# A change to a kernel

A Trainium2 kernel in raw Bass. Each change is traced through the code before it is run; then its result is given, and at the end why.

## The inputs

From the reference program:

~~~python
D_MODEL = 2048
BATCH = 1
SEQ = 256
DEPTH = 2
GRID_W = 64
CTX_LEN = 256
HEAD_DIM = 128
A_Q_HEADS = 8
A_KV_HEADS = 2
B_Q_HEADS = 8
B_KV_HEADS = 2
WINDOW = 128
ATTN_BLOCK = 128
ROPE_THETA = 10000.0
AXIS_DIM = HEAD_DIM // 2
Q_WIDTH = (A_Q_HEADS + B_Q_HEADS) * HEAD_DIM
KV_WIDTH = (A_KV_HEADS + B_KV_HEADS) * HEAD_DIM
ATTN_IN_WIDTH = Q_WIDTH + 2 * KV_WIDTH
HYENA_ORDER = 2
HYENA_IN_WIDTH = (HYENA_ORDER + 1) * D_MODEL
SHORT_CONV = 3
FILTER_EMB = 33
FILTER_HIDDEN = 64
DECAY_TARGET = 1e-2
FAST_DECAY_PCT = 0.3
SLOW_DECAY_PCT = 1.5
MAX_DECAY = math.log(DECAY_TARGET) / FAST_DECAY_PCT
MIN_DECAY = math.log(DECAY_TARGET) / SLOW_DECAY_PCT
D_FF = 4 * D_MODEL
N_MOD = 6
N_ATTN_LAYERS = (DEPTH + 1) // 2
N_HYENA_LAYERS = DEPTH // 2
EPS = 1e-6
kernel_name = 'hybrid_swa_axial_hyena_dit_block'
_drawn_inputs = setup_inputs
def setup_inputs(seed: int = 0) -> dict:
    key = jax.random.key(seed)
    ks = iter(jax.random.split(key, 40))
    def nrm(shape, scale):
        return scale * jax.random.normal(next(ks), shape, jnp.float32)
    D = D_MODEL
    NA = N_ATTN_LAYERS
    NH = N_HYENA_LAYERS
    return {
        'x': nrm((BATCH, SEQ, D), 1.0),
        'c': nrm((BATCH, D), 1.0),
        'ctx': nrm((BATCH, CTX_LEN, D), 1.0),
        'c_ctx': nrm((D,), 1.0),
        'mod_w': nrm((DEPTH, D, N_MOD * D), 0.5 * D ** -0.5),
        'mod_b': nrm((DEPTH, N_MOD * D), 0.01),
        'norm_mix_g': 1.0 + nrm((DEPTH, D), 0.02),
        'norm_mlp_g': 1.0 + nrm((DEPTH, D), 0.02),
        'attn_w_in': nrm((NA, D, ATTN_IN_WIDTH), D ** -0.5),
        'attn_w_out': nrm((NA, Q_WIDTH, D), Q_WIDTH ** -0.5),
        'attn_sink': nrm((NA, A_Q_HEADS), 1.0),
        'attn_q_norm': 1.0 + nrm((NA, HEAD_DIM), 0.02),
        'attn_k_norm': 1.0 + nrm((NA, HEAD_DIM), 0.02),
        'hy_w_in': nrm((NH, D, HYENA_IN_WIDTH), D ** -0.5),
        'hy_b_in': nrm((NH, HYENA_IN_WIDTH), 0.01),
        'hy_conv_w': nrm((NH, SHORT_CONV, HYENA_IN_WIDTH), SHORT_CONV ** -0.5),
        'hy_conv_b': nrm((NH, HYENA_IN_WIDTH), 0.01),
        'hy_f_w1': nrm((NH, FILTER_EMB, FILTER_HIDDEN), FILTER_EMB ** -0.5),
        'hy_f_b1': nrm((NH, FILTER_HIDDEN), 0.1),
        'hy_f_freq1': 1.0 + nrm((NH, FILTER_HIDDEN), 0.02),
        'hy_f_w2': nrm((NH, FILTER_HIDDEN, FILTER_HIDDEN), FILTER_HIDDEN ** -0.5),
        'hy_f_b2': nrm((NH, FILTER_HIDDEN), 0.1),
        'hy_f_freq2': 1.0 + nrm((NH, FILTER_HIDDEN), 0.02),
        'hy_f_w3': nrm((NH, FILTER_HIDDEN, HYENA_ORDER * D), FILTER_HIDDEN ** -0.5),
        'hy_skip': nrm((NH, HYENA_ORDER, D), 0.5),
        'hy_w_out': nrm((NH, D, D), D ** -0.5),
        'hy_b_out': nrm((NH, D), 0.01),
        'mlp_w1': nrm((DEPTH, D, D_FF), D ** -0.5),
        'mlp_w2': nrm((DEPTH, D_FF, D), D_FF ** -0.5),
        'final_g': 1.0 + nrm((D,), 0.02),
    }
def setup_inputs(seed=0):
    import zlib
    import numpy as np
    out = dict(_drawn_inputs(seed))
    spreads = {}
    factors = {'norm_mix_g': 2.884,
     'norm_mlp_g': 4.523,
     'attn_sink': 64.0,
     'attn_q_norm': 8.0,
     'attn_k_norm': 8.0,
     'hy_b_in': 12.164,
     'hy_conv_b': 12.977,
     'hy_f_freq1': 4.704,
     'hy_f_freq2': 5.087,
     'hy_b_out': 200.0,
     'final_g': 24.79}
    for name, (base, spread) in spreads.items():
        noise = np.random.default_rng([zlib.crc32(name.encode()), seed]).standard_normal(out[name].shape)
        drawn = base * np.exp(spread * noise) if base else spread * noise
        out[name] = jnp.asarray(drawn.astype(out[name].dtype))
    for name, factor in factors.items():
        out[name] = (out[name] * factor).astype(out[name].dtype)
    return out
~~~

## The kernel

This version passes the check below. Parts that the changes do not touch are left out, as marked.

~~~python
import math
from contextlib import ExitStack
import numpy as np
import concourse.bass as bass
from concourse import mybir
P = 128
D = 2048
TOK = 256
KB = D // P
D_FF = 4 * D
GRID_W = 64
HEAD = 128
THETA = 10000.0
WINDOW = 128
EPS = 1e-6
# ... lines 16 to 21 left out
HID = 64
# ... lines 23 to 25 left out
NFREQ = 256
N_MOD = 6
UNIT_KB = 4
UNIT_COLS = 256
SLAB = 1024
# ... lines 31 to 36 stand in the diff
F32R = mybir.dt.float32r
ACT = mybir.ActivationFunctionType
ALU = mybir.AluOpType
AX = mybir.AxisListType
ds = bass.ds
VECS = {}
_at = 0
for _name, _n in (("c", KB), ("c_ctx", KB), ("mod_b", 2 * N_MOD * KB), ("mix_g", 2 * KB), ("mlp_g", 2 * KB),
# ... lines 45 to 49 left out
IDENT, SWAP, N_CONST = 0, P, 2 * P
COS, SIN, MASK, N_ROPE = 0, TOK, 2 * TOK, 2 * TOK + 2 * P
NO_SINK = -1e30
def constants():
    f32 = np.float32
    ident = np.eye(P, dtype=f32)
# ... lines 56 to 68 left out
    const = np.concatenate([ident, swap], 1)
# ... lines 70 to 84 left out
    deltas = np.abs(np.linspace(MIN_DECAY, MAX_DECAY, D))
    decay = np.exp(-offs[:, None] * deltas[None])[mirrored].reshape(2, P, 4, 512).transpose(2, 1, 0, 3)
    return {k: np.ascontiguousarray(v, dtype=f32) for k, v in
            (("const", const), ("rope", rope), ("fwd", fwd), ("back", back), ("feats", feats), ("decay", decay))}
def build(nc, a):
    stack = ExitStack()
    def sem(name):
        return stack.enter_context(nc.semaphore(name))
    def sb(name, shape, dt=F32, scope=None):
        return (scope or stack).enter_context(nc.sbuf_tensor(name, shape, dt))
    with stack:
# ... lines 96 to 98 left out
        mod = sb("mod", [P, 2 * N_MOD * KB])
        mod_ctx = sb("mod_ctx", [P, 2 * KB])
        silu = sb("silu", [P, 2 * KB])
        gain = sb("gain", [P, 2 * KB])
        gate_bias = sb("gate_bias", [P, KB])
        ones = sb("ones", [P, 1])
        mod_part = sb("mod_part", [P, 2, SLAB // P])
# ... lines 106 to 110 left out
        tok_sum, tok_rs = sb("tok_sum", [P, 4]), sb("tok_rs", [P, 4])
        tap_sums = sb("tap_sums", [P, 2 * KB])
# ... lines 113 to 118 left out
        acc = sb("acc", [P, 2, SLAB])
# ... lines 120 to 124 left out
        plain_taps = sum_sb[:].rearrange("p a b t -> p a (b t)")
        with ExitStack() as early:
            s = early
            hid_a, hid_k, hid_1 = (sb(n, [HID, TOK], scope=s) for n in ("hid_a", "hid_k", "hid_1"))
            hid_2 = sb("hid_2", [HID, TOK], scope=s)
            f_w = sb("f_w", [HID, 2 * HID + 4], scope=s)
            feats = sb("feats", [FILTER_EMB, TOK], scope=s)
            w3 = sb("w3", [HID, 2, 2, 512], scope=s)
            decay = sb("decay", [P, 2, 2, 512], scope=s)
            taps = sb("taps", [P, 2, 2, 512], scope=s)
            start_part = sb("start_part", [P, 2, 4 * SLAB // P], scope=s)
            spec = sb("spec", [P, 4, 512], scope=s)
            acc_odd = sb("acc_odd", [P, 2, SLAB], scope=s)
            rows = sb("rows", [2, SLAB], scope=s)
            sum_sq = sb("sum_sq", [P, 4, 2 * TOK], scope=s)
            fwd0 = sb("fwd0", [P, 2 * NFREQ], scope=s)
        lat = sb("lat", [P, KB, 2 * TOK], F32R)
        alt = sb("alt", [P, KB, 2 * TOK], F32R)
        with ExitStack() as s:
            hm = sb("hm", [P, 2, 4, TOK], scope=s)
            sq = sb("sq", [P, 2, 4, TOK], scope=s)
            xc = sb("xc", [P, KB, TOK], scope=s)
# ... lines 147 to 161 left out
        ps = stack.enter_context(nc.psum_tensor("ps", [P, 8, 512], F32))
        ps_all = ps[:].rearrange("p b n -> p (b n)")
        spec_dram = nc.dram_tensor("spec_dram", (8, P, 4, 512), F32, kind="Internal").ap()
        ident = const[:, IDENT:IDENT + P]
# ... lines 166 to 168 left out
        def vec(name, i=0, n=1):
            return vecs[:, ds(VECS[name] + i, n)]
        in_const, in_vecs, in_x, in_ctx = sem("in_const"), sem("in_vecs"), sem("in_x"), sem("in_ctx")
# ... lines 172 to 174 left out
        in_w3 = [sem("in_w3_0"), sem("in_w3_1")]
        in_decay = [sem("in_decay_0"), sem("in_decay_1")]
# ... lines 177 to 179 left out
        units_done = sem("units_done")
        lo_copied, psum_free = sem("lo_copied"), sem("psum_free")
        slabs_used, acc_ready = sem("slabs_used"), sem("acc_ready")
        start_landed = [sem(f"start_landed{j}") for j in range(START_RING)]
        start_free = [sem(f"start_free{j}") for j in range(START_RING)]
# ... lines 185 to 191 stand in the diff
        gains, normed, norm_hi, norm_ready = sem("gains"), sem("normed"), sem("norm_hi"), sem("norm_ready")
        spread, modulated, scaled = sem("spread"), sem("modulated"), sem("scaled")
        x_hi_added = sem("x_hi_added")
        squared, hidden_hi, hidden_ready = sem("squared"), sem("hidden_hi"), sem("hidden_ready")
        centred, tapped = sem("centred"), sem("tapped")
        hid_mm, hid_v, hid_sin = sem("hid_mm"), sem("hid_v"), sem("hid_sin")
        taps_mm, taps_plain, taps_ready = sem("taps_mm"), sem("taps_plain"), sem("taps_ready")
        spec_mm, spec_copied, spec_stored = sem("spec_mm"), sem("spec_copied"), sem("spec_stored")
# ... lines 200 to 228 left out
        half = SLAB // P
# ... lines 230 to 244 left out
        def sp_iter(e, T, w, row, col, i, sl, filters={}, k=None):
            for n in range(8):
                e.wait_ge(split_ready, 8 * T + n - 3)
                src = w[ds(row + (n % 4) * UNIT_KB * P, UNIT_KB * P), ds(col + (n // 4) * UNIT_COLS, UNIT_COLS)]
# ... lines 249 to 255 left out
        def sp_filter(e, s_):
            e.wait_ge(spec_v, 12 * s_ + 6)
            e.dma_start(h_spec[:], spec_dram[ds(s_, 1)].rearrange("a p f c -> (a p) f c")).then_inc(h_landed, 16)
        def value_unit(buf, n):
            return buf[:, n % RING].rearrange("p (k a) n -> p k (a n)", k=2)
        def sp_values(e, T, w, col, sl):
            for n in range(8):
                e.wait_ge(split_ready, 8 * T + n - 3)
                src = w[2 * n * P:2 * (n + 1) * P, col:col + 4 * HEAD]
# ... lines 265 to 268 left out
        def start_slot(j):
            j %= START_RING
            return slab[:, j] if j < RING else raw[:, j - RING].rearrange("p k n -> p (k n)")
# ... lines 272 to 336 left out
        def pe_close(e, sl_count, fin, bank, halves=(0, 1)):
# ... lines 338 to 371 left out
                ins = e.tensor_tensor(mod[:, ds(at, half)], mod_part[:, h], vec("mod_b", at, half), ALU.add)
# ... lines 373 to 377 left out
                ins = e.tensor_tensor(mod[:, ds(at, half)], ps[:, bank, h * half:(h + 1) * half], vec("mod_b", at, half),
                                      ALU.add)
# ... lines 380 to 507 left out
        def act_iter(e, T, prev, cur, ctx={}, stats=None, after_unit=None, start=0):
# ... lines 509 to 616 left out
        def dve_enter(e, T, prev, k, r, norm, before=None, behind=None, finish=None):
# ... lines 618 to 641 left out
        def dve_rsqrt(e, r, sums, n, scale, eps, out, *waits, temps=(rs_a, rs_r, rs_y, rs_t)):
            for w in waits:
                e.wait_ge(*w)
            A, R, Y, Tm = (t[:, 0:n] for t in temps)
            e.tensor_scalar(A, sums, scale, eps, ALU.mult, ALU.add).then_inc(rs_v, 1)
            e.wait_ge(rs_v, 6 * r + 1)
            e.reciprocal(R, A).then_inc(rs_v, 1)
            e.wait_ge(rs_root, r + 1)
            e.tensor_tensor(Tm, Y, Y, ALU.mult).then_inc(rs_v, 1)
            e.wait_ge(rs_v, 6 * r + 3)
            e.tensor_tensor(Tm, Tm, A, ALU.mult).then_inc(rs_v, 1)
            e.wait_ge(rs_v, 6 * r + 4)
            e.tensor_scalar(Tm, Tm, -0.5, 1.5, ALU.mult, ALU.add).then_inc(rs_v, 1)
            e.wait_ge(rs_v, 6 * r + 5)
            e.tensor_tensor(out, Y, Tm, ALU.mult).then_inc(rs_v, 1)
            e.wait_ge(rs_v, 6 * r + 6)
        def act_root(e, r, n, temps=(rs_a, rs_r, rs_y, rs_t)):
            e.wait_ge(rs_v, 6 * r + 2)
            e.activation(temps[2][:, 0:n], temps[1][:, 0:n], ACT.Sqrt).then_inc(rs_root, 1)
# ... lines 661 to 665 left out
        def dve_normalise(e, k, src, gains_ap, shift_ap, dst, c):
            if c == 0:
                e.wait_ge(spread, max(k, 1))
            if k == 1:
                e.wait_ge(norm_ready, 4 + c)
            elif c >= 2:
                e.wait_ge(norm_ready, 4 * k + c - 1)
            e.tensor_tensor(norm_part(k, c), src[:, ds(4 * c, 4), :], factors(k),
                            ALU.mult).then_inc(normed, 1)
        def dve_norm_lo(e, k, src, gains_ap, shift_ap, dst, c):
            e.wait_ge(norm_hi, 4 * k + c + 1)
            e.tensor_tensor(dst[:, ds(4 * c, 4), TOK:2 * TOK], norm_part(k, c),
                            dst[:, ds(4 * c, 4), 0:TOK].bitcast(F32), ALU.subtract).then_inc(norm_ready, 1)
        def act_norm_hi(e, k, src, gains_ap, shift_ap, dst, c):
# ... lines 680 to 683 left out
            for kk in range(4):
                kb = ds(4 * c + kk, 1)
                ins = e.activation(h[:, kk], h[:, kk], ACT.Identity, bias=shift_ap[:, kb], scale=gains_ap[:, kb])
            ins.then_inc(modulated, 1)
            e.wait_ge(modulated, 4 * k + c + 1)
            e.activation(dst[:, ds(4 * c, 4), 0:TOK], h, ACT.Copy).then_inc(norm_hi, 1)
        def dve_gain(e, n, dst, scale_cols, g):
            e.scalar_tensor_tensor(dst, scale_cols, 1.0, g, ALU.add, ALU.mult).then_inc(gains, 1)
            e.wait_ge(gains, n)
        def mods(layer, s_):
            return mod[:, (layer * N_MOD + s_) * KB:(layer * N_MOD + s_ + 1) * KB]
        NORM_X = (0, x, gain[:, 0:KB], mods(0, 0), lat)
# ... lines 696 to 735 left out
        HB = SLAB // P
# ... lines 737 to 740 left out
        w_ff = D_FF // D
        block = stack.enter_context(nc.Block())
        @block.sync
        def _(e):
            e.dma_start(vecs[:], a["vecs"]).then_inc(in_vecs, 16)
            e.dma_start(f_w[:, :], a["f_w"]).then_inc(in_fw, 16)
            e.dma_start(feats[:], a["feats"]).then_inc(in_feats, 16)
# ... lines 748 to 769 stand in the diff
            sp_iter(e, T_K, a["attn_w_in"], 0, KV_COL, 0, SL_KV)
            e.wait_ge(norm_ready, 8)
            e.dma_start(rope[:], a["rope"]).then_inc(in_rope, 16)
            sp_values(e, T_V, a["attn_w_in"], KV_COL + KV_HEADS * HEAD, SL_KV)
            def swap_pair(p):
# ... lines 775 to 785 left out
            def woven_unit(m):
# ... lines 787 to 790 left out
                src = w[j * UNIT_KB * P:(j + 1) * UNIT_KB * P, col + g * UNIT_COLS:col + (g + 1) * UNIT_COLS]
                e.dma_start(raw[:, n % RING], src.rearrange("(k p) n -> p k n", p=P)
# ... lines 793 to 816 left out
            with e.Fori(2, 4) as i:
                sp_iter(e, T_OUT + i, a["attn_w_out"], 0, i * 512, i, SL_OUT)
            def mlp(layer, T, q_, sl_up, sl_down):
                sp_call(e, T, 4, a[f"mlp_w1_{layer}"], 0, q_ * D, sl_up)
                sp_call(e, T + 4, 4, a[f"mlp_w2_{layer}"], q_ * D, 0, sl_down)
            mlp(0, T_MLP0, 0, SL_UP0, sl_mlp0(0, 1))
            with e.Fori(1, w_ff) as q_:
                mlp(0, T_MLP0 + 8 * q_, q_, sl_mlp0(q_, 0), sl_mlp0(q_, 1))
            e.wait_ge(spec_stored, 9 * 16)
            for c in range(4):
                for k, part in enumerate((2, 0, 1)):
                    sp_iter(e, T_HY + 3 * c + k, a["hy_w_in"], 0, (c + part * 4) * 512, k, sl_hy(c) if k < 2 else None,
                            {(0, 4): 2 * c - 1, (1, 1): 0 if c == 0 else None, (2, 1): 2 * c if c else None}, k)
            for n in range(8):
                g, j = HOUT_ORDER[n]
                e.wait_ge(split_ready, 8 * T_HOUT + n - 3)
                src = a["hy_w_out"][j * UNIT_KB * P:(j + 1) * UNIT_KB * P, g * UNIT_COLS:(g + 1) * UNIT_COLS]
                e.dma_start(raw[:, n % RING], src.rearrange("(k p) n -> p k n", p=P)
# ... lines 835 to 838 left out
            with e.Fori(1, 4) as i:
                sp_iter(e, T_HOUT + i, a["hy_w_out"], 0, i * 512, i, SL_HOUT)
            mlp(1, T_MLP1, 0, SL_UP1, None)
            with e.Fori(1, w_ff) as q_:
                mlp(1, T_MLP1 + 8 * q_, q_, None, None)
            for c in range(4):
                e.wait_ge(normed, 4 * 5 + c + 1)
                e.dma_start(a["y"][:, 4 * c:4 * c + 4, :], (hm, sq)[c // 2][:, c % 2]).then_inc(stored[c], 16)
# ... lines 847 to 849 left out
        def _(e):
            e.sem_inc(units_done, 8)
            e.sem_inc(taps_mm, 4)
            e.sem_inc(mod_cols, 1)
# ... lines 854 to 860 left out
            e.wait_ge(silu_v, 3)
            e.wait_ge(in_fwd0, 16)
            e.wait_ge(in_const, 16)
            def pe_slab(c, r):
                j = PE_SLABS[r]
                e.wait_ge(start_landed[j % START_RING], 16 * (2 * c + j // START_RING + 1))
                pair = silu[:].rearrange("p (w k) -> p w k", w=2)[:, :, j]
                for b in range(2):
# ... lines 869 to 922 stand in the diff
            def under_values(n):
                if n == 1:
                    e.wait_ge(psum_free, 2 * (T_K + 1))
                if n in (1, 2):
                    pr = n - 1
                    e.wait_ge(b_scaled, 1 + pr)
                    for h in range(2):
                        mm = e.matmul(ps[:, 6 + pr, h * TOK:(h + 1) * TOK], swap,
                                      kt[:, 2 * pr + h, 0:TOK], start=True, stop=True)
                    mm.then_inc(k_swapped, 1)
                if n == 2:
                    for h in range(2):
                        for c in range(4):
                            e.wait_ge(k_squared, h + 1)
                            tb = h * 4 + c
                            mm = e.matmul(ps[:, 2, tb:tb + 1], k_sq[:, 2 * h + c // 2, (c % 2) * P:(c % 2 + 1) * P],
                                          ones[:, 0:1], start=True, stop=True)
                    mm.then_inc(kq_sums, 1)
                if n == 6:
                    e.wait_ge(rs_v, 6 * 2 + 6)
                    e.wait_ge(k_v, 4)
                    for h in range(2):
                        for c in range(4):
                            mm = e.matmul(ps[:, 6 + h, c * P:(c + 1) * P],
                                          rs_k[:, 4 * h + c:4 * h + c + 1].to_broadcast([P, P]),
                                          ident, start=True, stop=True)
                    mm.then_inc(k_spread, 1)
            pe_values(e, T_V, under_values)
            pe_close(e, M_ATT, FIN_KV, 3)
            def woven_unit(m):
                T, n = T_Q + m // 8, m % 8
                g, j = unit_of(T, n)
                if m == 4:
                    e.wait_ge(mod_ready, FIN_KV + 2)
# ... lines 957 to 962 left out
            def pe_step(s_):
# ... lines 964 to 973 left out
                if 3 <= s_ < 35:
# ... lines 975 to 979 left out
                    for kc in range(4):
                        mm = e.transpose(ps[:, 6, kc * P:(kc + 1) * P], probs[s_ % 3][:, kc * P:(kc + 1) * P], ident)
                    mm.then_inc(probs_turned, 1)
                p = pair_at(s_, 2)
                if p is not None and p >= 4:
                    e.wait_ge(q_squared, p - 3)
                    for h in range(2):
                        for tb in range(2):
                            at = 2 * h + tb
                            mm = e.matmul(ps[:, 2 * (p % 2), at:at + 1], lo_sum[:, p % 2, h, tb * P:(tb + 1) * P],
                                          ones[:, 0:1], start=True, stop=True)
                    mm.then_inc(kq_sums, 1)
# ... lines 992 to 1035 left out
            def turn(c, o, hf):
                e.wait_ge(folded[hf], 2 * c + o + 1)
                for tb in range(2):
                    for fb in range(2):
                        mm = e.transpose(ps[:, 5 + 2 * hf, tb * 256 + fb * P:tb * 256 + (fb + 1) * P],
                                         z_tok[:, hf, tb, fb * P:(fb + 1) * P], ident)
                mm.then_inc(turned, 1)
            def spectrum(c, o, hf):
                if c == 0 and o == 0:
                    e.wait_ge(in_fwd, 16)
                    e.wait_ge(mod_ready, FIN_HY + 1)
# ... lines 1047 to 1049 left out
                for f in range(4):
                    mm = e.matmul(ps[:, 4 + 2 * hf + f // 2, (f % 2) * 256:(f % 2 + 1) * 256],
                                  fwd[:, f * P:(f + 1) * P], z_tok[:, hf, SIDE[f], :], start=True, stop=True)
                mm.then_inc(z_spec, 1)
            def invert(c, o, hf):
# ... lines 1055 to 1057 left out
                for fb in range(2):
                    for f in range(4):
                        mm = e.matmul(ps[:, 4 + 2 * hf, fb * TOK:(fb + 1) * TOK],
                                      y_spec[:, hf, f, fb * P:(fb + 1) * P], back[:, f, :],
                                      start=(f == 0), stop=(f == 3))
                mm.then_inc(y_back, 1)
# ... lines 1064 to 1085 left out
            with e.Fori(1, 4) as i:
# ... lines 1087 to 1089 left out
            with e.Fori(1, w_ff - 1) as q_:
# ... lines 1091 to 1093 left out
        def _(e):
            e.sem_inc(hi_ready, 8)
            e.sem_inc(lo_copied, 2)
            e.sem_inc(spec_copied, 2)
            e.wait_ge(in_vecs, 16)
            e.activation(silu_e[:], vec("c", 0, 2 * KB), ACT.Exp, scale=-1.0).then_inc(silu_exp, 1)
            e.wait_ge(hid_v, 7)
# ... lines 1101 to 1107 stand in the diff
                        e.wait_ge(spec_mm, 4 * (2 * c + o) + f + 1)
                        e.activation(spec[:, f], ps[:, 2 + f % 2, :], ACT.Copy).then_inc(spec_copied, 1)
                        if f == 0:
# ... lines 1111 to 1127 stand in the diff
            for c in range(4):
                act_norm_hi(e, *NORM_X, c)
                if c < 2:
                    act_split(e, T_Q0, c + 2)
            act_iter(e, T_Q0, None, Queries(0), {5: 0, 7: 1}, start=4)
            act_root(e, 1, 32)
            act_iter(e, T_K, Queries(0), Keys(), {0: 2, 1: 3})
            def under_values(n):
                if n == 4:
                    e.wait_ge(psum_free, 2 * (T_K + 1))
                    for h in range(2):
                        e.activation(k_sq[:, 2 * h:2 * h + 2, :].rearrange("p a t -> p (a t)"), kt[:, 2 + h, :],
                                     ACT.Square).then_inc(k_squared, 1)
                if n == 6:
                    act_root(e, 2, 8)
            act_iter(e, T_V, Keys(), Values(), after_unit=under_values)
            def act_step(s_):
# ... lines 1145 to 1155 left out
                if s_ < 32:
                    e.wait_ge(row_max, s_ + 1)
                    m = sm[:, s_ % 2]
                    e.activation(probs[s_ % 3][:], ps[:, 4 + s_ % 2, :], ACT.Exp, bias=m[:, 0:1],
                                 scale=rs_q[:, s_:s_ + 1], accum_out=m[:, 1:2])
                    e.activation(m[:, 2:3], vec("sink", s_ // 2), ACT.Exp, bias=m[:, 0:1]).then_inc(exp_done, 1)
# ... lines 1162 to 1166 left out
                if p is not None and p >= 4:
                    e.wait_ge(psum_free, pair_done(p))
                    e.wait_ge(kq_sums, p - 3)
                    e.activation(lo_sum[:, p % 2], q_pair(p), ACT.Square).then_inc(q_squared, 1)
                p = pair_at(s_, 2)
                if p is not None and p >= 4:
                    act_root(e, p - 1, 4)
# ... lines 1174 to 1190 left out
            def mlps(layer, k):
                mlp(layer, 0, None)
                def before(q_):
# ... lines 1194 to 1261 left out
            def scale_last(c):
                e.wait_ge(squares, squares_before(5) + (5 if c == 3 else c + 1))
                for f in range(4 * c, 4 * c + 4):
                    xf = x[:, f]
                    ins = e.activation(xf, xf, ACT.Identity, scale=vec("final_g", f))
                ins.then_inc(scaled, 1)
# ... lines 1268 to 1273 left out
            act_root(e, 10, 2)
            scale_last(3)
        @block.vector
        def _(e):
            e.sem_inc(split_ready, 8)
            e.sem_inc(psum_free, 2)
            e.sem_inc(slabs_used, 4)
            for j in range(START_RING):
                e.sem_inc(start_free[j], 1)
            e.sem_inc(mod_ready, 1)
            e.sem_inc(taps_ready, 4)
            e.sem_inc(sq_summed, 2)
            e.sem_inc(start_summed, 1)
            e.sem_inc(spec_stored, 16)
            e.sem_inc(head_ready, 2)
            e.sem_inc(spec_v, 6)
            for hf in range(2):
                e.sem_inc(conv_v[hf], 1)
            e.memset(ones[:], 1.0).then_inc(started, 1)
            e.wait_ge(silu_exp, 1)
            e.tensor_scalar(silu_e[:], silu_e[:], 1.0, None, ALU.add).then_inc(silu_v, 1)
            e.wait_ge(silu_v, 1)
            e.reciprocal(silu[:], silu_e[:]).then_inc(silu_v, 1)
            e.wait_ge(silu_v, 2)
            e.tensor_tensor(silu[:], silu[:], vec("c", 0, 2 * KB), ALU.mult).then_inc(silu_v, 1)
            def hidden_arg(n, b, fr):
                e.wait_ge(hid_mm, n + 1)
                e.tensor_scalar(hid_a[:], ps[0:HID, n, 0:TOK], b, fr, ALU.add, ALU.mult).then_inc(hid_v, 1)
                e.wait_ge(hid_v, 7 * n + 1)
                e.tensor_scalar(hid_k[:], hid_a[:], 1.0 / (2.0 * math.pi), MAGIC, ALU.mult, ALU.add).then_inc(hid_v, 1)
                e.wait_ge(hid_v, 7 * n + 2)
                e.tensor_scalar(hid_k[:], hid_k[:], MAGIC, None, ALU.subtract).then_inc(hid_v, 1)
                parts = [6.28125, 0.0019340515136718750]
                parts.append(2.0 * math.pi - sum(parts))
                for m, part in enumerate(parts):
                    e.wait_ge(hid_v, 7 * n + 3 + m)
                    e.scalar_tensor_tensor(hid_a[:], hid_k[:], -part, hid_a[:], ALU.mult, ALU.add).then_inc(hid_v, 1)
                e.wait_ge(hid_v, 7 * n + 6)
                e.tensor_scalar(hid_a[:], hid_a[:], 3.1415925, -3.1415925, ALU.min, ALU.max).then_inc(hid_v, 1)
            e.wait_ge(in_fw, 16)
# ... lines 1314 to 1376 stand in the diff
            dve_iter(e, T_Q0, None, Queries(0), 0, None, None, {5: 0, 7: 1}, start=4)
            dve_rsqrt(e, 1, tap_sums[:], 32, 0.5, EPS, rs_filter[:], (rows_copied, 4))
            dve_iter(e, T_K, Queries(0), Keys(), 0, SL_KV, None, {0: 2, 1: 3})
            qn, kn = vec("q_norm"), vec("k_norm")
            sin_b = sin.rearrange("p (a t) -> p a t", a=1).to_broadcast([P, 2, TOK])
            cos_b = cos.rearrange("p (a t) -> p a t", a=1).to_broadcast([P, 2, TOK])
            def rotate_keys(dst, bank, n):
                e.tensor_tensor(k_sin, ps[:, bank, :].rearrange("p (a t) -> p a t", a=2), sin_b, ALU.mult)
                e.tensor_tensor(dst, dst, cos_b, ALU.mult).then_inc(k_v, 1)
                e.wait_ge(k_v, n + 1)
                e.tensor_tensor(dst, dst, k_sin, ALU.add).then_inc(k_v, 1)
                e.wait_ge(k_v, n + 2)
            def under_values(n):
                if n == 4:
                    e.tensor_scalar(neg_sink[:], vec("sink", 0, HEADS), -1.0, None, ALU.mult)
# ... lines 1392 to 1398 left out
                if n == 6:
                    dve_rsqrt(e, 2, ps[:, 2, 0:8], 8, 1.0 / HEAD, EPS, rs_k[:], (kq_sums, 1))
# ... lines 1401 to 1403 left out
            def rotate_pair(p):
# ... lines 1405 to 1409 left out
                e.tensor_tensor(q_pair(p), q_pair(p), turned_q, ALU.add).then_inc(q_v, 1)
                e.wait_ge(q_v, 3 * p + 3)
            def dve_step(s_):
                if s_ >= 6 and s_ % 2 == 0:
                    head = (s_ - 6) // 2
                    e.wait_ge(head_hi, head + 1)
                    e.tensor_tensor(alt[:, head, TOK:2 * TOK], ps[:, 7, 0:TOK],
                                    alt[:, head, 0:TOK].bitcast(F32), ALU.subtract).then_inc(head_ready, 1)
                if s_ < 32:
# ... lines 1419 to 1422 left out
                    if s_ < 16:
                        part = scores_s[:, (1 - s_ % 2) * P:(2 - s_ % 2) * P]
                        e.tensor_tensor(part, part, mask[:, s_ % 2, :], ALU.add).then_inc(scored_v, 1)
                        e.wait_ge(scored_v, scored(s_) + 1)
                    e.tensor_reduce(m[:, 3:4], scores_s, AX.X, ALU.max, negate=True).then_inc(scored_v, 1)
# ... lines 1428 to 1430 left out
                if 1 <= s_ < 33:
                    m = sm[:, (s_ - 1) % 2]
                    e.wait_ge(exp_done, s_)
                    e.tensor_tensor(m[:, 1:2], m[:, 1:2], m[:, 2:3], ALU.add).then_inc(scored_w, 1)
# ... lines 1435 to 1662 left out
~~~

## The check

Each version is built for the chip and then run in the instruction-level simulator with its race detector on. The run must end, and the outputs must be finite and agree with the reference within bounds. A version can fail by a data race, a semaphore race, a deadlock, NaN or inf, wrong values, a read of memory that it has not written, or a refusal by the build. The simulator fills memory that was never written with NaN and refuses most reads of bytes that still belong to an earlier tile. The race detector takes semaphore waits and drains, with what follows from them, as order. Queue order serves between TensorE's matmuls and transposes, except in the row-tile case below; on another engine it does not order a compute instruction's write after an earlier compute instruction's read, whatever the distance. It also counts as data races, when nothing orders them, two engines on one PSUM bank and 32-partition quadrant, reads included; two matmuls from different row tiles of one tiling mode into one bank and quadrant; and two Pool instructions in which different Q7 cores both read or both write the same 16 partitions, the cores being counted from each operand's start partition. A wait on an engine's compute instruction covers its earlier compute instructions. Most reads of SBUF or PSUM bytes last written under another tensor's name are refused, padding included.

## Change 1, to the kernel above

~~~diff
--- before.py
+++ after.py
@@ -31,6 +31,7 @@
 RING = 4
 PE_SLABS = (1, 3, 5, 7, 9, 11, 13, 14)
 SIDE = (0, 1, 1, 0)
+X_LOADS = {(0, 4): 0, (0, 7): 1, (0, 10): 2, (1, 4): 3, (1, 7): 4, (1, 10): 5, (2, 4): 6, (2, 7): 7}
 START_RING = 8
 MAGIC = 1.5 * 2.0 ** 23
 F32 = mybir.dt.float32
@@ -185,7 +186,8 @@
         rows_copied, start_turned, start_summed = sem("rows_copied"), sem("start_turned"), sem("start_summed")
         sq_summed, stat_summed, sq_added = sem("sq_summed"), sem("stat_summed"), sem("sq_added")
         mod_cols, mod_ready, mod_summed = sem("mod_cols"), sem("mod_ready"), sem("mod_summed")
-        started = sem("started")
+        started, sq_half, start_reduced, closed_v = sem("started"), sem("sq_half"), sem("start_reduced"), sem("closed_v")
+        start_done = sem("start_done")
         silu_exp, silu_v = sem("silu_exp"), sem("silu_v")
         squares, square_sums = sem("squares"), sem("square_sums")
         rs_v, rs_root = sem("rs_v"), sem("rs_root")
@@ -748,22 +750,21 @@
             e.dma_start(const[:], a["const"]).then_inc(in_const, 16)
             e.dma_start(fwd0[:], a["fwd"]).then_inc(in_fwd0, 16)
             e.wait_ge(started, 1)
-            with e.Fori(0, 2) as cc:
-                for par in range(2):
-                    c = 2 * cc + par
-                    for j in range(16):
-                        e.wait_ge(start_free[j % START_RING], 2 * c + j // START_RING + 1)
-                        e.dma_start(start_slot(j), a["mod_w"][0, j * P:(j + 1) * P, ds(c * SLAB, SLAB)]
-                                    ).then_inc(start_landed[j % START_RING], 16)
-                        if j == 1:
-                            e.wait_ge(taps_mm, 2 * c + 2)
-                            e.dma_start(w3[:, par], a["w3"][:, :, ds(512 * c, 512)]).then_inc(in_w3[par], 16)
-                            e.wait_ge(taps_ready, 2 * c + 2)
-                            e.dma_start(decay[:, par], a["decay"][ds(c, 1)].rearrange("a p t n -> (a p) t n")
-                                        ).then_inc(in_decay[par], 16)
-                        if j in (4, 7):
-                            name, dst, signal = (("x", x, in_x), ("ctx", xc, in_ctx))[j // 7]
-                            e.dma_start(dst[:, ds(4 * c, 4), :], a[name][:, ds(4 * c, 4), :]).then_inc(signal, 16)
+            for c in range(4):
+                for j in range(16):
+                    e.wait_ge(start_free[j % START_RING], 2 * c + j // START_RING + 1)
+                    e.dma_start(start_slot(j), a["mod_w"][0, j * P:(j + 1) * P, c * SLAB:(c + 1) * SLAB]
+                                ).then_inc(start_landed[j % START_RING], 16)
+                    if j == 1:
+                        e.wait_ge(taps_mm, 2 * c + 2)
+                        e.dma_start(w3[:, c % 2], a["w3"][:, :, 512 * c:512 * (c + 1)]).then_inc(in_w3[c % 2], 16)
+                        e.wait_ge(taps_ready, 2 * c + 2)
+                        e.dma_start(decay[:, c % 2], a["decay"][c]).then_inc(in_decay[c % 2], 16)
+                    if (c, j) in X_LOADS:
+                        m = X_LOADS[c, j]
+                        name, dst, signal = (("x", x, in_x), ("ctx", xc, in_ctx))[m % 2]
+                        part = slice(m // 2 * 4, m // 2 * 4 + 4)
+                        e.dma_start(dst[:, part, :], a[name][:, part, :]).then_inc(signal, 16)
             for j in range(START_RING):
                 e.wait_ge(start_free[j], 4 * 2 + 1)
             sp_iter(e, T_Q0, a["attn_w_in"], 0, 0, 0, None)
@@ -869,54 +870,70 @@
                     mm = e.matmul(ps[0:2, 4 + b, :], pair, start_slot(j)[:, b * 512:(b + 1) * 512],
                                   start=(r == 0), stop=(r == len(PE_SLABS) - 1))
                 mm.then_inc(start_free[j % START_RING], 1)
-            with e.Fori(0, 2) as cc:
-                for par in range(2):
-                    c = 2 * cc + par
-                    for o in range(2):
-                        if o == 0:
-                            e.wait_ge(start_summed, c + 1)
-                        pe_slab(c, 4 * o)
-                        if o == 0:
-                            e.wait_ge(in_w3[par], 16 * (cc + 1))
-                        e.wait_ge(taps_ready, 2 * c + o + 4)
-                        for tb in range(2):
-                            mm = e.matmul(ps[:, tb, :], hid_2[:, tb * P:(tb + 1) * P], w3[:, par, o, :],
-                                          start=True, stop=True)
-                        mm.then_inc(taps_mm, 1)
-                        pe_slab(c, 4 * o + 1)
-                        if o == 1:
-                            pe_slab(c, 6)
-                            pe_slab(c, 7)
-                        e.wait_ge(taps_ready, 2 * c + o + 5)
-                        e.wait_ge(spec_copied, 4 * (2 * c + o) + 2)
-                        for b in range(4):
-                            for tb in range(2):
-                                e.transpose(ps[:, 6 + b // 2, (b % 2) * TOK + tb * P:(b % 2) * TOK + (tb + 1) * P],
-                                            taps[:, o, tb, b * P:(b + 1) * P], ident)
-                        for f in range(4):
-                            e.wait_ge(spec_copied, 4 * (2 * c + o) + f + 1)
-                            e.matmul(ps[:, 2 + f % 2, :], fwd0[:, f * P:(f + 1) * P], taps[:, o, SIDE[f], :],
-                                     start=True, stop=True).then_inc(spec_mm, 1)
-                        if o == 0:
-                            pe_slab(c, 2)
-                            pe_slab(c, 3)
+            def pe_filter(c, o):
+                e.wait_ge(taps_ready, 2 * c + o + 5)
+                e.wait_ge(spec_copied, 4 * (2 * c + o) + 2)
+                if o == 0:
+                    e.wait_ge(start_summed, c + 1)
+                for b in range(4):
+                    for tb in range(2):
+                        e.transpose(ps[:, 6 + b // 2, (b % 2) * TOK + tb * P:(b % 2) * TOK + (tb + 1) * P],
+                                    taps[:, o, tb, b * P:(b + 1) * P], ident)
+                if c == 3 and o == 0:
+                    e.wait_ge(stat_summed, 1)
+                for f in range(4):
+                    e.wait_ge(spec_copied, 4 * (2 * c + o) + f + 1)
+                    e.matmul(ps[:, 2 + f % 2, :], fwd0[:, f * P:(f + 1) * P], taps[:, o, SIDE[f], :],
+                             start=True, stop=True).then_inc(spec_mm, 1)
+            def pe_start_close(c, w, bank):
+                e.wait_ge(start_free[15 % START_RING], 2 * c + 3)
+                if w == 0:
                     e.wait_ge(rows_copied, c + 1)
-                    e.wait_ge(start_free[15 % START_RING], 2 * c + 3)
-                    for w in range(2):
-                        for b in range(half):
-                            e.transpose(ps[:, 4 + 2 * w + b // 4, (b % 4) * P:(b % 4 + 1) * P],
-                                        (acc, acc_odd)[par][:, w, b * P:(b + 1) * P], ident)
+                    e.wait_ge(spec_copied, 4 * (2 * c + 2) + 2)
                     for b in range(half):
-                        mm = e.transpose(ps[:, 0, 2 * b:2 * b + 2], rows[:, b * P:(b + 1) * P], ident[0:2, 0:2])
-                    mm.then_inc(start_turned, 1)
-            e.wait_ge(sq_summed, 10)
+                        e.transpose(ps[:, 2, 2 * b:2 * b + 2], rows[:, b * P:(b + 1) * P], ident[0:2, 0:2])
+                else:
+                    e.wait_ge(start_reduced, 2 * c + 1)
+                for b in range(half):
+                    mm = e.transpose(ps[:, bank + b // 4, (b % 4) * P:(b % 4 + 1) * P],
+                                     (acc, acc_odd)[c % 2][:, w, b * P:(b + 1) * P], ident)
+                mm.then_inc(start_turned, 1)
             for c in range(4):
-                for b in range(4):
-                    mm = e.matmul(ps[:, 1, 4 * c + b:4 * c + b + 1], sum_sq[:, c, b * P:(b + 1) * P], ones[:, 0:1],
-                                  start=True, stop=True)
-            mm.then_inc(square_sums, 8)
-            e.wait_ge(start_summed, 5)
+                if c:
+                    e.wait_ge(rows_copied, c)
+                pe_slab(c, 0)
+                if c:
+                    pe_start_close(c - 1, 0, 6)
+                for o in range(2):
+                    if o == 1:
+                        pe_slab(c, 4)
+                    e.wait_ge(in_w3[c % 2], 16 * (c // 2 + 1))
+                    e.wait_ge(taps_ready, 2 * c + o + 4)
+                    for tb in range(2):
+                        mm = e.matmul(ps[:, tb, :], hid_2[:, tb * P:(tb + 1) * P], w3[:, c % 2, o, :],
+                                      start=True, stop=True)
+                    mm.then_inc(taps_mm, 1)
+                    pe_slab(c, 4 * o + 1)
+                    if o == 0:
+                        if c:
+                            pe_start_close(c - 1, 1, 6)
+                        pe_slab(c, 2)
+                    if c == 3 and o == 0:
+                        e.wait_ge(sq_summed, 10)
+                        for i in range(4):
+                            for b in range(4):
+                                mm = e.matmul(ps[:, 3, 4 * i + b:4 * i + b + 1], sum_sq[:, i, b * P:(b + 1) * P],
+                                              ones[:, 0:1], start=True, stop=True)
+                        mm.then_inc(square_sums, 8)
+                    pe_filter(c, o)
+                    if o == 0:
+                        pe_slab(c, 3)
+                pe_slab(c, 6)
+                pe_slab(c, 7)
+            e.wait_ge(spec_copied, 4 * 8 + 2)
             pe_spread(e, 0, 4)
+            pe_start_close(3, 0, 4)
+            pe_start_close(3, 1, 0)
             pe_iter(e, T_Q0, lat, lambda j: (norm_ready, 1 + j))
             e.wait_ge(mod_ready, 2)
             pe_iter(e, T_K, lat, lambda j: (norm_ready, 5 + j), alt)
@@ -1101,7 +1118,12 @@
             e.activation(hid_1[:], hid_a[:], ACT.Sin).then_inc(hid_sin, 1)
             e.wait_ge(hid_v, 14)
             e.activation(hid_2[:], hid_a[:], ACT.Sin).then_inc(hid_sin, 1)
-            with e.Fori(0, 4) as c:
+            def square_inputs(m):
+                e.wait_ge(sq_summed, m + 1)
+                src, landed = ((x, in_x), (xc, in_ctx))[m % 2]
+                e.wait_ge(landed, 16 * (m // 2 + 1))
+                e.activation(sq[:, m % 2], src[:, m // 2 * 4:m // 2 * 4 + 4, :], ACT.Square).then_inc(squares, 1)
+            for c in range(4):
                 for o in range(2):
                     e.wait_ge(spec_stored, 16 * (2 * c + o + 1))
                     for f in range(4):
@@ -1111,17 +1133,17 @@
                             for b in range(4):
                                 turned_taps = ps[:, 6 + b // 2, (b % 2) * TOK:(b % 2 + 1) * TOK]
                                 e.activation(turned_taps, turned_taps, ACT.Square,
-                                             accum_out=tap_sums[:, ds(o * KB + 4 * c + b, 1)])
+                                             accum_out=tap_sums[:, o * KB + 4 * c + b:o * KB + 4 * c + b + 1])
                     e.wait_ge(spec_copied, 4 * (2 * c + o) + 4 + 2)
-                    e.dma_start(spec_dram[ds(2 * c + o, 1)].rearrange("a p f c -> (a p) f c"), spec[:]
-                                ).then_inc(spec_stored, 16)
-                    if o == 0:
-                        e.wait_ge(sq_summed, 2 * c + 2)
-                        for k, (src, landed) in enumerate(((x, in_x), (xc, in_ctx))):
-                            e.wait_ge(landed, 16 * (c + 1))
-                            e.activation(sq[:, k], src[:, ds(4 * c, 4), :], ACT.Square).then_inc(squares, 1)
+                    e.dma_start(spec_dram[2 * c + o], spec[:]).then_inc(spec_stored, 16)
+                    if o == 0 and c < 3:
+                        square_inputs(3 * c)
+                    if o == 0 and c == 3:
+                        act_root(e, 0, 4)
+                e.wait_ge(start_free[PE_SLABS[-1] % START_RING], 2 * c + 3)
                 e.activation(rows[:].rearrange("w (b n) -> w b n", b=2), ps[0:2, 4:6, :], ACT.Copy).then_inc(rows_copied, 1)
-            act_root(e, 0, 4)
+                for m in range(3 * c + 1, min(3 * c + 3, 8)):
+                    square_inputs(m)
             e.wait_ge(spec_stored, 9 * 16)
             act_split(e, T_Q0, 0)
             act_split(e, T_Q0, 1)
@@ -1314,63 +1336,78 @@
             b1, fr1, b2, fr2 = (f_w[:, 2 * HID + n:2 * HID + n + 1] for n in range(4))
             hidden_arg(0, b1, fr1)
             hidden_arg(1, b2, fr2)
-            with e.Fori(0, 2) as cc:
-                for par in range(2):
-                    c = 2 * cc + par
-                    sums = (acc, acc_odd)[par]
-                    mine = [j for j in range(16) if j not in PE_SLABS]
-                    for r, j in enumerate(mine):
-                        if r in (1, 5):
-                            o = r // 5
-                            e.wait_ge(taps_mm, 2 * c + o + 5)
-                            e.wait_ge(in_decay[par], 16 * (cc + 1))
-                            e.tensor_tensor(plain_taps, ps[:, 0:2, :], decay[:, par], ALU.mult).then_inc(taps_plain, 1)
-                            e.wait_ge(taps_plain, 2 * c + o + 1)
-                            e.tensor_tensor(taps[:, o, 0], plain_taps[:, 0], plain_taps[:, 1], ALU.add)
-                            e.tensor_tensor(taps[:, o, 1], plain_taps[:, 0], plain_taps[:, 1],
-                                            ALU.subtract).then_inc(taps_ready, 1)
-                        e.wait_ge(start_landed[j % START_RING], 16 * (2 * c + j // START_RING + 1))
-                        s_ = start_slot(j)
-                        if r == 0:
-                            e.tensor_scalar(sums[:, 0], s_, silu[:, 0:1], None, ALU.mult).then_inc(acc_ready, 1)
-                            e.tensor_scalar(sums[:, 1], s_, silu[:, KB:KB + 1], None,
-                                            ALU.mult).then_inc(start_free[j % START_RING], 1)
-                        else:
-                            before = mine[r - 1]
-                            e.wait_ge(acc_ready, len(mine) * c + r)
-                            e.scalar_tensor_tensor(sums[:, 0], s_, silu[:, j:j + 1], sums[:, 0],
-                                                   ALU.mult, ALU.add).then_inc(acc_ready, 1)
-                            e.wait_ge(start_free[before % START_RING], 2 * c + before // START_RING + 2)
-                            e.scalar_tensor_tensor(sums[:, 1], s_, silu[:, KB + j:KB + j + 1], sums[:, 1],
-                                                   ALU.mult, ALU.add).then_inc(start_free[j % START_RING], 1)
-                    for k in range(2):
-                        e.wait_ge(squares, 2 * c + k + 1)
-                        e.tensor_reduce(sum_sq[:, ds(c, 1), k * TOK:(k + 1) * TOK].rearrange("p a t -> p (a t)"),
-                                        sq[:, k].rearrange("p k t -> p t k"), AX.X, ALU.add).then_inc(sq_summed, 1)
-                    e.wait_ge(start_turned, c + 1)
-                    for w in range(2):
-                        ins = e.tensor_reduce(mod_part[:, w], ps[:, 4 + 2 * w:6 + 2 * w, :].rearrange(
-                            "p a (b k) -> p (a b) k", k=P), AX.X, ALU.add)
-                    ins.then_inc(silu_v, 1)
-                    e.wait_ge(silu_v, 4 + c)
-                    e.tensor_tensor(start_part[:, :, ds(half * c, half)], mod_part[:],
-                                    ps[:, 0, 0:2 * half].rearrange("p (b w) -> p w b", w=2), ALU.add).then_inc(start_summed, 1)
-            e.wait_ge(start_summed, 5)
-            for w, dst in enumerate((mod, mod_ctx)):
-                ins = e.tensor_tensor(dst[:, 0:2 * KB], start_part[:, w], vec("mod_b", 0, 2 * KB), ALU.add)
-            ins.then_inc(mod_ready, 1)
+            def start_taps(c, o):
+                e.wait_ge(taps_mm, 2 * c + o + 5)
+                e.wait_ge(in_decay[c % 2], 16 * (c // 2 + 1))
+                e.tensor_tensor(plain_taps, ps[:, 0:2, :], decay[:, c % 2], ALU.mult).then_inc(taps_plain, 1)
+                e.wait_ge(taps_plain, 2 * c + o + 1)
+                e.tensor_tensor(taps[:, o, 0], plain_taps[:, 0], plain_taps[:, 1], ALU.add)
+                e.tensor_tensor(taps[:, o, 1], plain_taps[:, 0], plain_taps[:, 1],
+                                ALU.subtract).then_inc(taps_ready, 1)
+            def sum_squares(m):
+                b = sq[:, m % 2]
+                e.wait_ge(squares, m + 1)
+                e.tensor_tensor(b[:, 0:2], b[:, 0:2], b[:, 2:4], ALU.add).then_inc(sq_half, 1)
+                e.wait_ge(sq_half, m + 1)
+                e.tensor_tensor(sum_sq[:, m // 2, m % 2 * TOK:(m % 2 + 1) * TOK], b[:, 0], b[:, 1],
+                                ALU.add).then_inc(sq_summed, 1)
+            def start_close(c, w, bank):
+                e.wait_ge(start_turned, 2 * c + w + 1)
+                e.tensor_reduce(mod_part[:, w], ps[:, bank:bank + 2, :].rearrange("p a (b k) -> p (a b) k", k=P),
+                                AX.X, ALU.add).then_inc(start_reduced, 1)
+                e.wait_ge(start_reduced, 2 * c + w + 1)
+                e.tensor_tensor(start_part[:, w, half * c:half * (c + 1)], mod_part[:, w],
+                                ps[:, 2, 0:2 * half].rearrange("p (b w) -> p w b", w=2)[:, w], ALU.add
+                                ).then_inc(closed_v, 1)
+                if w == 1:
+                    e.sem_inc(start_summed, 1)
+            mine = [j for j in range(16) if j not in PE_SLABS]
+            for c in range(4):
+                sums = (acc, acc_odd)[c % 2]
+                for r, j in enumerate(mine):
+                    if c and r == 1:
+                        start_close(c - 1, 0, 6)
+                    if r in (2, 6):
+                        start_taps(c, r // 6)
+                    if c and r == 3:
+                        start_close(c - 1, 1, 6)
+                        for m in range(3 * c - 2, min(3 * c, 8)):
+                            sum_squares(m)
+                    if c < 3 and r == 5:
+                        sum_squares(3 * c)
+                    if c == 3 and r == 5:
+                        e.wait_ge(square_sums, 8)
+                        e.tensor_reduce(tok_sum[:], ps[:, 3, 0:16].rearrange("p (c b) -> p b c", b=4), AX.X,
+                                        ALU.add).then_inc(stat_summed, 1)
+                    e.wait_ge(start_landed[j % START_RING], 16 * (2 * c + j // START_RING + 1))
+                    s_ = start_slot(j)
+                    if r == 0:
+                        e.tensor_scalar(sums[:, 0], s_, silu[:, 0:1], None, ALU.mult).then_inc(acc_ready, 1)
+                        e.tensor_scalar(sums[:, 1], s_, silu[:, KB:KB + 1], None,
+                                        ALU.mult).then_inc(start_free[j % START_RING], 1)
+                    else:
+                        before = mine[r - 1]
+                        e.wait_ge(acc_ready, len(mine) * c + r)
+                        e.scalar_tensor_tensor(sums[:, 0], s_, silu[:, j:j + 1], sums[:, 0],
+                                               ALU.mult, ALU.add).then_inc(acc_ready, 1)
+                        e.wait_ge(start_free[before % START_RING], 2 * c + before // START_RING + 2)
+                        e.scalar_tensor_tensor(sums[:, 1], s_, silu[:, KB + j:KB + j + 1], sums[:, 1],
+                                               ALU.mult, ALU.add).then_inc(start_free[j % START_RING], 1)
+                    if c == 3 and r == 6:
+                        e.wait_ge(stat_summed, 1)
+                        dve_rsqrt(e, 0, tok_sum[:], 4, 1.0 / D, EPS, tok_rs[:])
+            dve_normalise(e, *NORM_X, 0)
+            dve_normalise(e, *NORM_X, 1)
+            for w, dst, bank in ((0, mod, 4), (1, mod_ctx, 0)):
+                start_close(3, w, bank)
+                e.wait_ge(closed_v, 7 + w)
+                e.tensor_tensor(dst[:, 0:2 * KB], start_part[:, w], vec("mod_b", 0, 2 * KB), ALU.add).then_inc(start_done, 1)
+                e.wait_ge(start_done, w + 1)
+                dve_gain(e, w + 1, gain[:, w * KB:(w + 1) * KB], (mods(0, 1), mod_ctx[:, KB:2 * KB])[w], vec("mix_g", 0, KB))
+            e.sem_inc(mod_ready, 1)
             e.sem_inc(mod_summed, 1)
-            e.wait_ge(square_sums, 8)
-            e.tensor_reduce(tok_sum[:], ps[:, 1, 0:16].rearrange("p (c b) -> p b c", b=4), AX.X,
-                            ALU.add).then_inc(stat_summed, 1)
-            e.wait_ge(stat_summed, 1)
-            dve_rsqrt(e, 0, tok_sum[:], 4, 1.0 / D, EPS, tok_rs[:])
-            e.wait_ge(mod_ready, 2)
-            dve_gain(e, 1, gain[:, 0:KB], mods(0, 1), vec("mix_g", 0, KB))
-            dve_gain(e, 2, gain[:, KB:2 * KB], mod_ctx[:, KB:2 * KB], vec("mix_g", 0, KB))
-            dve_normalise(e, *NORM_X, 0)
             for c in range(4):
-                if c < 3:
+                if 1 <= c < 3:
                     dve_normalise(e, *NORM_X, c + 1)
                 dve_split(e, T_Q0, c)
                 dve_norm_lo(e, *NORM_X, c)
~~~

### Trace

1. Hunks in order.
- `X_LOADS` maps (c, j) to m = 0..7.
- New semaphores are `sq_half, start_reduced, closed_v, start_done`.
- SP: `Fori` becomes a Python loop, and the x and ctx loads move to `X_LOADS` places on `in_x` and `in_ctx`.
- PE: `pe_filter` uses banks 6, 7, 2, 3. `pe_start_close` uses banks 6-7 (for c=3, 4-5 and 0-1), with row turns in bank 2. Square sums move to bank 3. `pe_spread` comes before the last close.
- ACT: `square_inputs(m)` uses `sq[:, m % 2]`. `act_root(e, 0, 4)` moves into c=3. The rows copy gets a `start_free` wait.
- DVE: `start_taps` at r=2 and r=6, `sum_squares`, `start_close`, statistics at c=3, and two normalises before the gains.

2. SP loads. x has m = 0, 2, 4, 6 and ctx has m = 1, 3, 5, 7. `slice(m // 2 * 4, ...)` gives 0:4 up to 12:16, so all 16 blocks load. `square_inputs` waits `16 * (m // 2 + 1)`. Could m=2's load, issued at (0,10), help to meet the wait of 16 for m=0? Nothing printed orders the m=0 wait before it. In the previous version (0,4) and (1,4) also lacked such an order: issue at (1,4) needs frees of slabs 8 to 12 only, and none follows ACT's `in_x` wait. That version was accepted, so the detector evidently did not report this pair there. Some risk remains.

3. `w3` at c=2 waits `taps_mm` 6 = preset 4 + two matmul groups of c=0, which frees parity 0. `decay` at c=2 waits `taps_ready` 6. Both hold; c=3 needs 8 of each, which is c=1's pair.

4. Slabs. PE owns 1, 3, 5, 7, 9, 11, 13, 14; DVE owns 0, 2, 4, 6, 8, 10, 12, 15. `start_free[6]` starts at 1 and gets DVE's 6 and PE's 14, so 2c+3 means both are done. ACT's rows copy is therefore after the last slab matmul in banks 4-5. It also follows `pe_start_close(c-1, 0)`, which reads old `rows` earlier on PE. `pe_slab(c, 0)` waits `rows_copied` c before reopening banks 4-5.

5. Banks 6-7. `pe_start_close(c-1, 0, 6)` waits `spec_copied` 8c+2 = preset 2 plus 8 per c. ACT's in-place squares come before those copies. For w=1, `start_reduced >= 2(c-1)+1` means that DVE has finished reading banks 6-7 for w=0. Closed.

6. Bank 2 holds the turned rows. DVE reads it for w=0 and w=1; PE next writes it at f=0 of `pe_filter(c, 0)`, behind `e.wait_ge(start_summed, c + 1)`. The signal is `e.sem_inc(start_summed, 1)` right after the add carrying `closed_v`, with no wait on `closed_v`. Is the add's read finished? The Trainium skill's PSUM page warns that an increment on a trailing nop is no completion signal. Other cover: at c=3 PE waits `sq_summed` 10, whose last increment follows `start_close(2, 1)` on DVE. At c=1 and c=2 `taps_ready` 2c+5 comes from r=2, before the r=3 close, so only `start_summed` serves. The reduce is waited by `start_reduced`, so banks 6-7 are safe and only the small bank 2 read is exposed. The check's rule is that a wait on an engine's compute instruction covers its earlier compute instructions; if it applies to `sem_inc`, this closes. Eight transposes also stand in front of f=0. This is a main risk.

7. `acc`/`acc_odd`: DVE at c+1 overwrites the buffer of c-1; its `start_turned` waits 2c-1 and 2c ran during c and cover both PE reads. `mod_part` is rewritten one c later; `acc_ready` waits on later DVE instructions cover its old read.

8. Squares. ACT makes m=0; 1,2; 3; 4,5; 6; 7. DVE sums 0 at c=0 r=5; 1,2 and 3 at c=1; 4,5 and 6 at c=2; 7 at c=3 r=3. All eight occur. ACT waits `sq_summed >= m+1` with preset 2, so m=2 needs sum 0, the same buffer. `sq_half` m+1 orders the second add. The final value is 10, as PE requires.

9. Deadlock at c=3. DVE r=5 waits `square_sums`, which PE issues after `sq_summed` 10 (r=3) and slabs 1, 3, 5. PE then waits `taps_ready` 11 (r=2), `start_summed` 4 and `stat_summed` 1 (r=5). DVE r=6 takes `taps_mm` 12, reached after filter (3,0), slabs 7 and 9 and `taps_ready` 11. After slab 12, rsqrt needs `rs_root`; ACT reaches `act_root` after copies of (3,0). PE can proceed. Slab 15's load needs slab 7, done before o=1. No cycle.

10. Bank 3 at c=3: ACT's last copy is covered by `spec_copied` 26, and DVE's reduce by `stat_summed` before f=1. Tap sums for rsqrt 1 still wait `rows_copied` 4.

11. Last close. Banks 4-5: `rows_copied` 4. Banks 0-1: `start_free[7]` 9 follows `start_taps(3,1)`. Bank 2: `spec_copied` 34. The bodies of `pe_spread` and `factors` are left out; the 4 matches `act_root`'s column count, and the wait on `spec_copied` fits a bank outside 4-5. Later `pe_iter(T_Q0)` waits `norm_ready` 1, which follows both DVE closes.

12. `lat` and `alt` reuse the bytes of the early buffers. Early sizes: hid 4096, f_w 528, feats 1024, w3, decay and taps 8192 each, so `start_part` begins near 30224, then spec and `acc_odd` near 38672. Normalised chunks 0 and 1 write below 16384, over hid, w3 and decay, whose readers precede `spread` or `normed`. `start_part` lies in block 14's low half, written by DVE itself after `start_done` 2. `acc_odd` and `rows` lie in `alt`, written only after `normed` 5, which follows `start_turned` 8. `spec` is guarded by `spec_stored` 9 × 16.

13. Does ACT read `gain` and `mod` too early? Normalises 0 and 1 now come before `dve_gain(e, 1, ...)`, so `normed` no longer covers them. `act_norm_hi` has four lines left out before its activations, enough for a `gains` wait, but unseen. No printed line shows a fault, and none closes it.

14. `sq` and `hm` before the normalise: `spread` follows `sq_summed` 10, so old square reads are over. Chunks 2 and 3 wait `norm_ready` 1 and 2, issued by the loop's c=0 and c=1; no self-wait.

15. Weighing: no certain fault is printed. The riskiest new access is DVE's bank 2 read against filter f=0; the line closing it is `e.wait_ge(start_summed, c + 1)`, if the increment counts as following the add. Next is ACT's gain read. Either would be a data race. The forecast leans to a pass.

Verdict before the run: it passes the check (chance of passing: 63 in 100).

### Result

The version failed with a data race.

~~~text
PsumBankConflict: PSUM bank conflict (core 0): PE WRITE(ps) and the earlier DVE READ(ps) both use PSUM bank 2, partitions 0-31, and nothing orders them: the earlier instruction is DVE instruction #55 and engine PE is only synchronized with DVE instructions through #54.
Prior Instruction I-14285 : DVE TensorTensor wait:S[start_reduced]>=2 out=[dt.float32@start_part_set+32:[[64, 128], [1, 8]]] in=[dt.float32@mod_part_set+8:[[16, 128], [1, 8]], dt.float32@ps_set+1025:[[4096, 128], [2, 8]]] op=AluOpType.add  update:S[closed_v]++1
Current Instruction I-2376 :  PE Matmult wait:S[spec_copied]>=9 out=[dt.float32@ps_set+1024:[[4096, 128], [1, 512]]] in=[dt.float32@taps_set:[[2048, 128], [1, 512]], dt.float32@fwd0_set:[[512, 128], [1, 128]]] start_tensor_calc=True stop_tensor_calc=True tile_size=(128, 128) tile_position=(0, 0)  update:S[spec_mm]++1
~~~

## Trying a fix

Step 6 found it: `start_close(0, 1, 6)`'s add (waits `start_reduced` 2, reads bank 2) is DVE #55; `pe_filter(1, 0)`'s f=0 matmul, waiting `spec_copied` 9, knows only #54. The bare `sem_inc` does not cover the add, so `closed_v` must be waited first.

~~~diff
--- before.py
+++ after.py
@@ -1361,4 +1361,5 @@
                                 ).then_inc(closed_v, 1)
                 if w == 1:
+                    e.wait_ge(closed_v, 2 * c + 2)
                     e.sem_inc(start_summed, 1)
             mine = [j for j in range(16) if j not in PE_SLABS]
~~~

Each `start_close` adds one to `closed_v`, so after w=1 of pass c the count is 2c+2, and the wait covers both adds. `start_summed` then carries that order to the filter's write of bank 2. DVE waits only on its own issued add, so no deadlock arises. The remaining risk is a second fault that this one hid, chiefly ACT's read of `gain` and `mod` behind left-out lines. A pass is likely. Chance of passing: 85 in 100.

The patched version passed the check.

The run confirms that the wait on `closed_v` orders the bank 2 read before the filter's write, and that no second fault stops the check; the patched version was not run on a chip. The patch cures the fault. DVE's queue now waits for the add to complete before the `sem_inc`. A wait for `closed_v` of `2 * c` in `pe_filter` would place the order on PE instead. Whether ACT waits before its read of `gain` and `mod` stands in left-out lines; the pass shows only that the check finds no fault there.

## Why change 1 failed

The deciding rule is on the Trainium skill's PSUM page: a sequencer increment can fire while the engine instruction is in flight. So the bare `sem_inc` carries, of the compute before it, only what its queue had already waited for or drained. Before the change, `.then_inc(start_summed, 1)` sat on the `tensor_tensor` that read the turned rows, so PE's wait covered the read.

The chip hazard is therefore real in kind. The add is eight elements per partition and eight transposes precede the matmul, so an actual collision looks improbable; not run.

The trace in hindsight. Step 6 reached the exact pair, quoted the increment and recalled the skill's warning, then let the pair go. It offered the rule that a wait on an engine's compute instruction covers its earlier compute instructions, "if it applies to `sem_inc`", and added that eight transposes stand in front. A bare `sem_inc` is no engine instruction. The transposes delay the matmul by time only, and a race detector takes waits as order.

The diff showed it: the new code moved the increment off the add and left `closed_v` to DVE alone. Step 6 had itself established that at c=1 and c=2 nothing else serves, and that `sq_summed` 10 covers c=3. Step 15 then ranked this pair first yet leaned to a pass.

The other concerns, the shared `in_x` counts of step 2 and the `gain` read of step 13, are untouched by the repair, and the patched version passed the check. That pass does not settle the shared DMA counts on a chip.

To carry over. When a change moves a semaphore increment from a compute instruction to a separate `sem_inc`, look for a wait, before the `sem_inc`, on the completion of that instruction or of a later one on the same engine, or for a drain; without one, the increment does not order the instruction's reads and writes before what another engine does after waiting on it, and some other wait must do so.
